# A change to a kernel

A Trainium2 kernel in raw Bass for eight cores. Each change is traced through the code before it is run; then its result is given, and at the end why.

## The inputs

From the reference program:

~~~python
D_MODEL = 1024
BATCH = 8
SEQ = 8192
DEPTH = 1
HEAD_DIM = 64
N_Q_HEADS = 8
N_KV_HEADS = 2
GQA_GROUP = N_Q_HEADS // N_KV_HEADS
D_ATTN = N_Q_HEADS * HEAD_DIM
D_KV = N_KV_HEADS * HEAD_DIM
D_CONV = D_MODEL - D_ATTN
D_MIX = D_ATTN + D_CONV
D_IN = D_ATTN + 2 * D_KV + 3 * D_CONV
WINDOW = 128
BLOCK = 128
CONV_WIDTH = 3
D_FF = 2816
ROPE_THETA = 10000.0
EPS = 1e-6
N_MOD = 6
def setup_inputs(seed: int = 0) -> dict:
    key = jax.random.key(seed)
    ks = jax.random.split(key, 20)
    f32 = jnp.float32
    nrm = lambda k, shape, scale: (jax.random.normal(k, shape, f32) * scale)
    gain = lambda k, shape: 1.0 + 0.05 * jax.random.normal(k, shape, f32)
    L = DEPTH
    return {
        "x": jax.random.normal(ks[0], (BATCH, SEQ, D_MODEL), f32),
        "c": jax.random.normal(ks[1], (BATCH, D_MODEL), f32),
        "positions": jnp.arange(SEQ, dtype=jnp.int32)[None, :]
                     + jax.random.randint(ks[2], (BATCH, 1), 0, 4096, dtype=jnp.int32),
        "ada_w": nrm(ks[3], (L, D_MODEL, N_MOD * D_MODEL), 0.5 * D_MODEL ** -0.5),
        "ada_b": nrm(ks[4], (L, N_MOD * D_MODEL), 0.02),
        "norm1_g": gain(ks[5], (L, D_MODEL)),
        "w_in": nrm(ks[6], (L, D_MODEL, D_IN), D_MODEL ** -0.5),
        "b_in": nrm(ks[7], (L, D_IN), 0.02),
        "conv_w": nrm(ks[8], (L, CONV_WIDTH, D_CONV), CONV_WIDTH ** -0.5),
        "attn_sinks": nrm(ks[9], (L, N_Q_HEADS), 0.5),
        "out_norm_attn_g": gain(ks[10], (L, D_ATTN)),
        "out_norm_conv_g": gain(ks[11], (L, D_CONV)),
        "w_o": nrm(ks[12], (L, D_MIX, D_MODEL), D_MIX ** -0.5),
        "norm2_g": gain(ks[13], (L, D_MODEL)),
        "w_up": nrm(ks[14], (L, D_MODEL, 2 * D_FF), D_MODEL ** -0.5),
        "ffn_conv_w": nrm(ks[15], (L, CONV_WIDTH, D_FF), CONV_WIDTH ** -0.5),
        "ffn_conv_b": nrm(ks[16], (L, D_FF), 0.02),
        "w_down": nrm(ks[17], (L, D_FF, D_MODEL), D_FF ** -0.5),
        "final_norm_g": gain(ks[18], (D_MODEL,)),
    }
~~~

## The kernel

This version passes the check below. Parts that the changes do not touch are left out, as marked.

~~~python
import math
from contextlib import ExitStack
import numpy as np
import concourse.bass as bass
import concourse.mybir as mybir
from concourse.bass_utils import run_bass_kernel_spmd
F32 = mybir.dt.float32
BF16 = mybir.dt.bfloat16
I32 = mybir.dt.int32
AF = mybir.ActivationFunctionType
ALU = mybir.AluOpType
D = 1024
DFF = 2816
NJ = DFF // 128
T = 512
EPS = 1e-6
C1 = 6.28125
C2 = 2 * math.pi - 6.28125
NWI = 2
NWU = 3
NWD = 8
A_KIND = ["q", "q", "q", "q", "k"] + ["xs", "gb", "gc"] * 4
TF = 160.0
TM = 152.0
DELTA = 0.10
MSPAN = 0.84
def staged(n, names, cost):
    for t in range(n + len(names) - 1):
        for s in range(len(names) - 1, -1, -1):
            if 0 <= t - s < n:
                yield names[s], t - s
        yield None, cost
def mixer_order(c):
    yield "rope_a", 0
    yield None, 2.0
    yield "rope_b", 0
    yield None, 2.0
    yield "trig", 0
    yield None, 1.0
    yield "sq1", 0
    yield None, 2.0
    yield "rstd1", 0
    yield None, 2.0
    yield from staged(4, ["xn1", "tr1", "ev1"], 2.5)
    yield from staged(21, ["win", "win_ev", "win_ss"], 2.2)
    yield from staged(5, ["rope_mm", "rope_ev"], 1.8)
    yield "rc0", 0
    yield None, 1.2
    for it in range(2):
        yield "rc1", it
        yield None, 1.2
        yield "rc2", it
        yield None, 1.2
    for cc in range(4):
        yield "ycn", cc
        if cc % 2 == 1:
            yield None, 1.2
    yield from staged(4, ["sc", "pv", "anorm", "ayn", "atr", "aev"], 2.2)
    yield from staged(8, ["wo", "wo_ev"], 2.2)
    yield "sq2", 0
    yield None, 2.0
    yield "rstd2", 0
    yield None, 2.0
    yield from staged(4, ["xn2", "tr2", "ev2"], 2.5)
def ffn_order(c):
    yield from staged(NJ, ["up", "conv", "gate"], 4.3)
    for ph in range(2):
        for j in range(NJ):
            yield "dn", ph * NJ + j
            yield None, 1.1
        for tt in range(4):
            yield "dn_ev", ph * 4 + tt
            if tt % 2 == 1:
                yield None, 1.0
    yield "sq3", 0
    yield None, 1.0
    yield "rstd3", 0
    yield None, 1.0
    for hf in range(2):
        yield "fin", hf
        yield None, 1.0
def schedule(NCH):
# ... lines 83 to 85 left out
    tf = tm = 0.0
# ... lines 87 to 108 left out
def score_tiles(c, qb):
    kbs = (["prev"] if c * 4 + qb > 0 else []) + ["cur"]
    return [(g, kb) for g in range(2) for kb in kbs]
def psum_uses(order):
    count = [0] * 8
    uses = {}
    def use(key, bank):
        uses[key] = (bank, count[bank])
        count[bank] += 1
# ... lines 118 to 122 left out
    for n, c, i in order:
# ... lines 124 to 127 left out
        elif n == "win_ss" and i == 7:
            use(("ss", c, 0), 7)
# ... lines 130 to 137 left out
        elif n in ("atr", "wo"):
# ... lines 139 to 148 left out
def build_nc(S):
    NCH = S // T
    nc = bass.Bass("TRN2", target_bir_lowering=False)
    order = schedule(NCH)
    uses = psum_uses(order)
    def din(name, shape, dt=F32):
        return nc.dram_tensor(name, shape, dt, kind="ExternalInput").ap()
# ... lines 156 to 168 left out
    gattn_d = din("gattn", [1, 512])
    gconv_d = din("gconv", [128, 4])
# ... lines 171 to 180 left out
    out_d = nc.dram_tensor("out", [S, D], F32, kind="ExternalOutput").ap()
    ws_bf = nc.dram_tensor("ws_bf", [9 + NJ, 128, 8 * 256], BF16, kind="Internal").ap()
    wdn_bf = nc.dram_tensor("wdn_bf", [DFF, D], BF16, kind="Internal").ap()
    with ExitStack() as stack:
        def sb(name, shape, dt=F32):
            return stack.enter_context(nc.sbuf_tensor("sb_" + name, shape, dt))
        def sem(name):
            return stack.enter_context(nc.semaphore(name))
        ps = [stack.enter_context(nc.psum_tensor(f"ps{i}", [128, 512], F32)) for i in range(8)]
        psb = [p[:].bitcast(BF16) for p in ps]
        xin = [sb(f"xin{i}", [128, 4, D]) for i in range(2)]
# ... lines 192 to 197 left out
        Wo_sb = sb("Wo_sb", [128, 8, D], BF16)
# ... lines 199 to 209 left out
        yat = sb("yat", [128, 512])
        ynb = [sb(f"ynb{i}", [128, 512], BF16) for i in range(2)]
        xs_sb = [sb(f"xs_sb{i}", [128, T]) for i in range(2)]
        ub = [sb(f"ub{i}", [128, T + 2]) for i in range(2)]
        ucar = sb("ucar", [128, 4, 2])
        cbuf = [sb(f"cbuf{i}", [128, T]) for i in range(2)]
        yconv = sb("yconv", [128, 4, T])
        ysq = [sb(f"ysq{i}", [128, T], BF16) for i in range(2)]
        rstd_c = sb("rstd_c", [128, T])
        rc_v = sb("rc_v", [128, T])
        rc_t = sb("rc_t", [128, T])
        ang, kf, rr, absr = rc_v, rc_t, cbuf[0], cbuf[1]
        yT = sb("yT", [128, 8, T], BF16)
# ... lines 223 to 225 left out
        stt_ = sb("stt_", [128, 24])
        rs_v = sb("rs_v", [128, 24])
        rs_y = sb("rs_y", [128, 24])
        rs_t = sb("rs_t", [128, 24])
        den = sb("den", [128, 8])
        rec = sb("rec", [128, 8])
        junk_m = cbuf[1][:].bitcast(BF16)
        junk_f = a1b[1][:].bitcast(BF16)
# ... lines 234 to 246 left out
        g_b = [fT32[:, 0:1024], fT32[:, 1024:2048]]
        wd_stg = [fT32[:, 2048:3072], fT32[:, 3072:4096]]
        wd_ob = [fT32[:, 4096:4608].bitcast(BF16), fT32[:, 4608:5120].bitcast(BF16)]
        wo_stg = yT[:].rearrange("p k t -> p (k t)").bitcast(F32).rearrange("p (k n) -> p k n", k=2)
        bcol = sb("bcol", [128, 17])
# ... lines 252 to 255 left out
        gattn_b = sb("gattn_b", [128, 512])
        gconv = sb("gconv", [128, 4])
# ... lines 258 to 263 left out
        ones_b = sb("ones_b", [128, 128], BF16)
# ... lines 265 to 268 left out
        ps_full = [sem(f"ps{b}_full") for b in range(8)]
        ps_free = [sem(f"ps{b}_free") for b in range(8)]
        d_small = sem("d_small")
# ... lines 272 to 284 left out
        s_const = sem("dve_const")
        s_adaread = sem("pe_ada_read")
        s_mod = sem("dve_mod")
        s_wo = sem("dve_wo")
        s_wdm = sem("dve_wdown")
        s_rr = sem("dve_rr")
        s_trig = sem("act_trig")
        s_sq = sem("act_sq")
        s_sqa = sem("act_sq_attn")
        s_sq3 = sem("act_sq_final")
        s_xn = sem("dve_xn")
        s_c0 = sem("act_conv0")
        s_ysq = sem("act_ysq")
        s_ss = sem("pe_ss")
        s_qk = sem("dve_qk")
        s_ycn = sem("dve_ycn")
        s_ynb = sem("dve_ynb")
# ... lines 302 to 304 left out
        s_fin = sem("dve_fin")
        v_seq = sem("dve_seq")
        a_seq = sem("act_seq")
        def freed(key):
            b, n = uses[key]
            return ps_free[b], n + 1
        def filled(key):
            b, n = uses[key]
            return ps_full[b], n + 1
        block = stack.enter_context(nc.Block())
        @block.tensor
        def _(e):
            def start_use(key):
                b, n = uses[key]
                if n > 0:
                    e.wait_ge(ps_free[b], n)
                return ps[b], psb[b], ps_full[b]
# ... lines 322 to 340 left out
            for n, c, i in order:
# ... lines 342 to 349 left out
                elif n == "win":
# ... lines 351 to 357 left out
                    for kc in range(8):
# ... lines 359 to 361 left out
                        else:
                            tt = i - 17
                            ins = e.matmul(p[:, 0:128], lhsT=hTm[:, kc, tt * 128:(tt + 1) * 128], rhs=buf[:, kc, 128:256],
                                           start=kc == 0, stop=kc == 7)
                    ins.then_inc(full, 1)
                elif n == "win_ss" and i < 17 and A_KIND[i] == "gc":
                    cc = (i - 5) // 3
                    if cc == 0:
                        start_use(("ss", c, 0))
                    e.wait_ge(s_ysq, 4 * c + cc + 1)
                    ins = e.matmul(ps[7][:, :], lhsT=ones_b[:], rhs=ysq[cc % 2][:], start=cc == 0, stop=cc == 3)
                    ins.then_inc(ps_full[7] if cc == 3 else s_ss, 1)
                elif n == "rope_mm":
                    e.wait_ge(*freed(("win", c, i)))
                    p, _, full = start_use((n, c, i))
                    e.matmul(p[:, :], lhsT=rperm_b[:], rhs=qkraw[:, i, :], start=True, stop=True).then_inc(full, 1)
# ... lines 378 to 414 left out
                elif n == "wo":
                    tt, h = divmod(i, 2)
                    if i == 0:
                        e.wait_ge(s_ycn, 4 * (c + 1))
                        if c == 0:
                            e.wait_ge(s_wo, 4)
                    e.wait_ge(*freed(("atr", c, tt)))
                    p, _, full = start_use((n, c, i))
                    for kc in range(8):
# ... lines 424 to 454 left out
        def _(e):
            na = 0
            e.wait_ge(d_small, 19 * 16)
            e.activation(out=ca[:], in_=ccol[:], func=AF.Silu).then_inc(s_ca, 1)
            e.activation(out=esink[:], in_=sinks_b[:], func=AF.Exp).then_inc(s_ca, 1)
            for n, c, i in order:
                slot = c % 2
# ... lines 462 to 470 left out
                elif n == "sq1":
                    e.wait_ge(s_trig, c + 1)
                    for tt in range(4):
                        if tt % 2 == 0:
                            e.wait_ge(d_x[slot][tt // 2], 16 * (c // 2 + 1))
                        if 8 * c + tt > 0:
                            e.wait_ge(s_sq, 8 * c + tt)
                        e.activation(out=junk_m, in_=xin[slot][:, tt, :], func=AF.Square,
                                     accum_out=stt_[:, tt:tt + 1]).then_inc(s_sq, 1)
                elif n == "sq2":
                    for tt in range(4):
                        e.wait_ge(*freed(("wo", c, 2 * tt)))
                        e.wait_ge(*freed(("wo", c, 2 * tt + 1)))
                        if tt == 0:
                            e.wait_ge(s_sqa, 4 * (c + 1))
                        else:
                            e.wait_ge(s_sq, 8 * c + 4 + tt)
                        e.activation(out=junk_m, in_=xin[slot][:, tt, :], func=AF.Square,
                                     accum_out=stt_[:, 4 + tt:5 + tt]).then_inc(s_sq, 1)
                elif n == "sq3":
                    for tt in range(4):
                        e.wait_ge(*freed(("dn", c, tt)))
                        e.wait_ge(*freed(("dn", c, 4 + tt)))
                        if tt == 0:
                            e.wait_ge(*freed(("val", c, NJ - 1)))
                        else:
                            e.wait_ge(s_sq3, 4 * c + tt)
                        e.activation(out=junk_f, in_=xin[slot][:, tt, :], func=AF.Square,
                                     accum_out=stt_[:, 8 + tt:9 + tt]).then_inc(s_sq3, 1)
                elif n in ("ev1", "ev2"):
                    hT, ac, sh = (hTm, a1c, sh1) if n == "ev1" else (hTf, a2c, sh2)
# ... lines 502 to 510 left out
                elif n == "win_ev" and i < 17:
# ... lines 512 to 525 left out
                    elif kind == "gb":
                        e.wait_ge(*freed(key))
                        e.activation(out=cbuf[cc % 2][:], in_=ub[cc % 2][:, 2:T + 2], func=AF.Copy,
                                     scale=cw[:, cc * 3 + 2:cc * 3 + 3]).then_inc(s_c0, 1)
                    else:
                        e.wait_ge(*freed(key))
                        if cc >= 2:
                            e.wait_ge(s_ss, 3 * c + cc - 1)
                        e.activation(out=ysq[cc % 2][:], in_=yconv[:, cc, :], func=AF.Square).then_inc(s_ysq, 1)
# ... lines 535 to 541 left out
                elif n == "anorm":
                    e.wait_ge(*freed(("pv", c, 2 * i + 1)))
                    e.wait_ge(*freed(("pv", c, 2 * i)))
                    if i > 0:
                        e.wait_ge(s_sqa, 4 * c + i)
                    e.activation(out=junk_m[:, 0:512], in_=yat[:], func=AF.Square,
                                 accum_out=stt_[:, 12 + i:13 + i]).then_inc(s_sqa, 1)
                elif n == "aev":
                    key = ("atr", c, i)
# ... lines 551 to 570 left out
        def _(e):
            nv = 0
            def rsqrt_newton(v, y, t, nv):
                e.wait_ge(v_seq, nv)
                e.tensor_scalar(out=y.bitcast(I32), in0=v.bitcast(I32), scalar1=-0.5, scalar2=1597463007.0,
                                op0=ALU.mult, op1=ALU.add).then_inc(v_seq, 1)
                nv += 1
                for _ in range(2):
                    e.wait_ge(v_seq, nv)
                    e.tensor_tensor(out=t, in0=y, in1=y, op=ALU.mult).then_inc(v_seq, 1)
                    e.wait_ge(v_seq, nv + 1)
                    e.tensor_tensor(out=t, in0=t, in1=v, op=ALU.mult).then_inc(v_seq, 1)
                    e.wait_ge(v_seq, nv + 2)
                    e.tensor_scalar(out=t, in0=t, scalar1=-0.5, scalar2=1.5, op0=ALU.mult, op1=ALU.add).then_inc(v_seq, 1)
                    e.wait_ge(v_seq, nv + 3)
                    e.tensor_tensor(out=y, in0=y, in1=t, op=ALU.mult).then_inc(v_seq, 1)
                    nv += 4
                return nv
            def rstd(col, k, n_inv, nv):
                e.tensor_scalar(out=rs_v[:, col:col + k], in0=stt_[:, col:col + k], scalar1=n_inv, scalar2=EPS,
                                op0=ALU.mult, op1=ALU.add).then_inc(v_seq, 1)
                return rsqrt_newton(rs_v[:, col:col + k], rs_y[:, col:col + k], rs_t[:, col:col + k], nv + 1)
            e.wait_ge(d_small, 19 * 16)
# ... lines 594 to 599 left out
            e.memset(ones_b[:], 1.0)
            e.memset(halfpi[:], math.pi / 2)
            e.memset(ucar[:].rearrange("p a b -> p (a b)"), 0.0)
# ... lines 603 to 625 left out
            e.wait_ge(*freed(("g", 0, 0)))
            e.wait_ge(*freed(("g", 0, 1)))
            for q4 in range(4):
                e.wait_ge(d_wo, 16 * (q4 + 1))
                e.tensor_tensor(out=Wo_sb[:, 2 * q4:2 * q4 + 2, :], in0=wo_stg,
                                in1=g_b[0].unsqueeze(1).broadcast_to([128, 2, D]), op=ALU.mult).then_inc(s_wo, 1)
            e.wait_ge(*freed(("g", 1, 0)))
            e.wait_ge(*freed(("g", 1, 1)))
            for j in range(NJ):
                s = j % 2
# ... lines 636 to 639 left out
            for n, c, i in order:
                slot = sK = c % 2
                if n == "rope_a":
                    e.wait_ge(d_pos, 16 * (c + 1))
                    if c > 0:
                        e.wait_ge(s_ycn, 4 * c)
                    e.tensor_copy(out=kf[:], in_=posi[:]).then_inc(v_seq, 1)
                    e.wait_ge(v_seq, nv + 1)
                    e.tensor_scalar(out=ang[:], in0=kf[:], scalar1=invf[:, 0:1], scalar2=None, op0=ALU.mult).then_inc(v_seq, 1)
# ... lines 649 to 656 left out
                elif n == "rope_b":
# ... lines 658 to 663 left out
                    e.tensor_scalar(out=rr[:], in0=rr[:], scalar1=3.1415925, scalar2=-3.1415925, op0=ALU.min,
                                    op1=ALU.max).then_inc(s_rr, 1)
                elif n in ("rstd1", "rstd2"):
                    w = int(n == "rstd2")
                    e.wait_ge(s_sq, 8 * c + 4 * w + 4)
                    nv = rstd(4 * w, 4, 1.0 / D, nv)
                elif n in ("xn1", "xn2"):
                    w = int(n == "xn2")
                    m = (2 * c + w) * 4 + i
                    e.wait_ge(v_seq, nv)
# ... lines 674 to 707 left out
                elif n == "win_ev" and A_KIND[i] == "gc":
# ... lines 709 to 711 left out
                    e.wait_ge(v_seq, nv)
                    e.wait_ge(*filled(key))
                    e.scalar_tensor_tensor(out=yconv[:, cc, :], in0=ps[b][:, :], scalar=bcol[:, i:i + 1],
                                           in1=cbuf[cc % 2][:], op0=ALU.add, op1=ALU.mult).then_inc(ps_free[b], 1)
                elif n == "rope_ev":
                    key = ("rope_mm", c, i)
# ... lines 718 to 729 left out
                    else:
                        e.tensor_tensor(out=kz[sK][0][0:64, :], in0=t1[0:64, :], in1=t2[0:64, :], op=ALU.add)
                        e.tensor_tensor(out=kz[sK][1][64:128, :], in0=t1[64:128, :], in1=t2[64:128, :],
                                        op=ALU.add).then_inc(s_qk, 1)
                elif n == "rc0":
                    e.wait_ge(*filled(("ss", c, 0)))
                    e.wait_ge(s_rr, c + 1)
                    e.tensor_scalar(out=rc_v[:], in0=ps[7][:, :], scalar1=1.0 / 512, scalar2=EPS, op0=ALU.mult,
                                    op1=ALU.add).then_inc(ps_free[7], 1)
                    e.wait_ge(*freed(("ss", c, 0)))
                    e.tensor_scalar(out=rstd_c[:].bitcast(I32), in0=rc_v[:].bitcast(I32), scalar1=-0.5,
                                    scalar2=1597463007.0, op0=ALU.mult, op1=ALU.add).then_inc(v_seq, 1)
                    nv += 1
                elif n == "rc1":
                    e.wait_ge(v_seq, nv)
                    e.tensor_tensor(out=rc_t[:], in0=rstd_c[:], in1=rstd_c[:], op=ALU.mult).then_inc(v_seq, 1)
                    e.wait_ge(v_seq, nv + 1)
                    e.tensor_tensor(out=rc_t[:], in0=rc_t[:], in1=rc_v[:], op=ALU.mult).then_inc(v_seq, 1)
                    nv += 2
                elif n == "rc2":
                    e.wait_ge(v_seq, nv)
                    e.tensor_scalar(out=rc_t[:], in0=rc_t[:], scalar1=-0.5, scalar2=1.5, op0=ALU.mult,
                                    op1=ALU.add).then_inc(v_seq, 1)
                    e.wait_ge(v_seq, nv + 1)
                    e.tensor_tensor(out=rstd_c[:], in0=rstd_c[:], in1=rc_t[:], op=ALU.mult).then_inc(v_seq, 1)
                    nv += 2
                elif n == "ycn":
                    e.wait_ge(v_seq, nv)
                    e.scalar_tensor_tensor(out=yT[:, 4 + i, :], in0=yconv[:, i, :], scalar=gconv[:, i:i + 1], in1=rstd_c[:],
                                           op0=ALU.mult, op1=ALU.mult).then_inc(s_ycn, 1)
                elif n == "anorm":
# ... lines 761 to 775 left out
                    for g in range(2):
                        b, _ = uses[("pv", c, 2 * i + g)]
                        po = ps[b][:, 0:260].rearrange("p (h d) -> p h d", h=4)
                        e.tensor_tensor(out=yat[:, g * 256:(g + 1) * 256].rearrange("p (h d) -> p h d", h=4),
                                        in0=po[:, :, 0:64],
                                        in1=rec[:, g * 4:(g + 1) * 4].unsqueeze(2).broadcast_to([128, 4, 64]),
                                        op=ALU.mult).then_inc(ps_free[b], 1)
                elif n == "ayn":
                    e.wait_ge(s_sqa, 4 * c + i + 1)
                    nv = rstd(12 + i, 1, 1.0 / 512, nv)
                    if i >= 2:
                        e.wait_ge(*filled(("atr", c, i - 2)))
                    e.wait_ge(v_seq, nv)
                    e.scalar_tensor_tensor(out=ynb[i % 2][:], in0=yat[:], scalar=rs_y[:, 12 + i:13 + i], in1=gattn_b[:],
                                           op0=ALU.mult, op1=ALU.mult).then_inc(s_ynb, 1)
                elif n == "wo_ev":
                    tt, h = divmod(i, 2)
                    key = ("wo", c, i)
                    b, _ = uses[key]
                    e.wait_ge(*filled(key))
                    xc = xin[slot][:, tt, h * 512:(h + 1) * 512]
                    e.tensor_tensor(out=xc, in0=xc, in1=ps[b][:, :], op=ALU.add).then_inc(ps_free[b], 1)
# ... lines 798 to 825 left out
                elif n == "dn_ev":
                    ph, tt = divmod(i, 4)
                    e.wait_ge(*filled(("dn", c, i)))
                    xc = xin[slot][:, tt, ph * 512:(ph + 1) * 512]
                    e.tensor_tensor(out=xc, in0=xc, in1=ps[tt][:, :], op=ALU.add).then_inc(ps_free[tt], 1)
                elif n == "rstd3":
                    e.wait_ge(s_sq3, 4 * (c + 1))
                    nv = rstd(8, 4, 1.0 / D, nv)
                elif n == "fin":
                    e.wait_ge(v_seq, nv)
# ... lines 836 to 839 left out
        def _(e):
            def load_x(c, half):
                t0 = c * T + half * 256
                e.dma_start(out=xin[c % 2][:, half * 2:half * 2 + 2, :],
                            in_=x_d[t0:t0 + 256, :].rearrange("(t p) d -> p t d", p=128)).then_inc(d_x[c % 2][half], 16)
            def load_pos(c):
                e.dma_start(out=posi[:], in_=pos_d[0:1, c * T:(c + 1) * T].partition_broadcast(128)).then_inc(d_pos, 16)
            def ada_piece(v):
                e.dma_start(out=adasb[v % 2], in_=adaw_d[:, v * D:(v + 1) * D].rearrange("(k p) n -> p k n", p=128)
                            ).then_inc(d_ada[v % 2], 16)
            for i in range(3):
                e.dma_start(out=ws_bf[3 * i:3 * i + 3], in_=winl_d[3 * i:3 * i + 3]).then_inc(d_cwi[i], 16)
            ada_piece(0)
            ada_piece(1)
            e.wait_ge(s_adaread, 1)
            ada_piece(2)
            e.wait_ge(s_adaread, 2)
            ada_piece(3)
            e.wait_ge(*filled(("g", 0, 1)))
            ada_piece(4)
            e.wait_ge(s_adaread, 3)
            ada_piece(5)
            for i in range(6):
                j0, j1 = 4 * i, min(NJ, 4 * i + 4)
                e.dma_start(out=ws_bf[9 + j0:9 + j1], in_=wupl_d[j0:j1]).then_inc(d_cwu[i], 16)
            e.wait_ge(*filled(("modc", 0, 0)))
            for half in range(2):
                load_x(0, half)
            load_pos(0)
            if NCH > 1:
                e.wait_ge(*filled(("g", 1, 1)))
                for half in range(2):
                    load_x(1, half)
            for n, c, i in order:
                if n == "trig" and c + 1 < NCH:
                    e.wait_ge(s_rr, c + 1)
                    load_pos(c + 1)
                elif n == "fin":
                    t0 = c * T + i * 256
                    e.wait_ge(s_fin, 4 * c + 2 * (i + 1))
                    e.dma_start(out=out_d[t0:t0 + 256, :].rearrange("(t p) d -> p t d", p=128),
                                in_=xin[c % 2][:, i * 2:(i + 1) * 2, :]).then_inc(d_out[c % 2][i], 16)
                    if c + 2 < NCH:
                        e.wait_ge(d_out[c % 2][i], 16 * (c // 2 + 1))
                        load_x(c + 2, i)
            for s in range(2):
                for h in range(2):
                    if NCH > s:
                        e.wait_ge(d_out[s][h], 16 * ((NCH - s + 1) // 2))
        @block.sync
        def _(e):
            def small(dst, src):
                e.dma_start(out=dst, in_=src).then_inc(d_small, 16)
# ... lines 893 to 900 left out
            small(gattn_b[:], gattn_d[0:1, :].partition_broadcast(128))
            small(gconv[:], gconv_d[:, :])
# ... lines 903 to 926 left out
            def load_wi(k):
                c, p = divmod(k, 9)
                if c == 0:
                    e.wait_ge(d_cwi[p // 3], 16)
                if k >= NWI:
                    c0, p0 = divmod(k - NWI, 9)
                    e.wait_ge(*filled(("win", c0, 20 if p0 == 8 else 2 * p0 + 1)))
                e.dma_start(out=wsi[k % NWI][:], in_=ws_bf[p].rearrange("p (k n) -> p k n", k=8)).then_inc(d_wi[k % NWI], 16)
            def load_wu(k):
                c, j = divmod(k, NJ)
                if c == 0:
                    e.wait_ge(d_cwu[j // 4], 16)
                if k >= NWU:
                    e.wait_ge(*filled(("val", *divmod(k - NWU, NJ))))
                e.dma_start(out=wsu[k % NWU][:], in_=ws_bf[9 + j].rearrange("p (k n) -> p k n", k=8)).then_inc(d_wu[k % NWU], 16)
            def load_wd(k):
                cp, j = divmod(k, NJ)
                c, ph = divmod(cp, 2)
                if k >= NWD:
                    cp0, j0 = divmod(k - NWD, NJ)
                    if j0 < NJ - 1:
                        e.wait_ge(s_wd, cp0 * (NJ - 1) + j0 + 1)
                    else:
                        e.wait_ge(*filled(("dn", cp0 // 2, cp0 % 2 * 4 + 3)))
                e.dma_start(out=wdn[k % NWD][:], in_=wdn_bf[j * 128:(j + 1) * 128, ph * 512:(ph + 1) * 512]
                            ).then_inc(d_wd[k % NWD], 16)
# ... lines 953 to 972 left out
def _host_consts():
# ... lines 974 to 986 left out
    invf = np.tile(inv, 4)[:, None].astype(np.float32)
    return ident, rperm, masks, invf
def _col(v):
    v = np.asarray(v, dtype=np.float32)
    return np.ascontiguousarray(v.reshape(-1, 128).T)
def _prep_shared(ada_w, ada_b, norm1_g, w_in, b_in, conv_w, attn_sinks, out_norm_attn_g, out_norm_conv_g, w_o,
# ... lines 993 to 998 left out
    cols = []
# ... lines 1000 to 1003 left out
    for cc in range(4):
# ... lines 1005 to 1008 left out
    cols = np.array(cols)
# ... lines 1010 to 1012 left out
    bcol = _col(bl[:17 * 128])
# ... lines 1014 to 1027 left out
    return {
# ... lines 1029 to 1038 left out
        "gattn": np.ascontiguousarray(np.asarray(out_norm_attn_g[0], f)[None, :]),
        "gconv": _col(out_norm_conv_g[0]),
# ... lines 1041 to 1051 left out
def run(x, c, positions, shared, n_cores, S):
    nc = build_nc(S)
    in_maps = []
    for b in range(n_cores):
        m = dict(shared)
        m["x"] = np.ascontiguousarray(np.asarray(x[b], np.float32))
        m["pos"] = np.ascontiguousarray(np.asarray(positions[b], np.int32)[None, :])
        m["ccol"] = _col(np.asarray(c[b], np.float32))
        in_maps.append(m)
    res = run_bass_kernel_spmd(nc, in_maps, core_ids=list(range(n_cores)))
    return np.stack([np.asarray(r["out"], np.float32) for r in res.results], axis=0), res
def kernel(x, c, positions, ada_w, ada_b, norm1_g, w_in, b_in, conv_w, attn_sinks, out_norm_attn_g, out_norm_conv_g,
           w_o, norm2_g, w_up, ffn_conv_w, ffn_conv_b, w_down, final_norm_g):
    x = np.asarray(x)
    B, S, _ = x.shape
    shared = _prep_shared(ada_w, ada_b, norm1_g, w_in, b_in, conv_w, attn_sinks, out_norm_attn_g, out_norm_conv_g, w_o,
                          norm2_g, w_up, ffn_conv_w, ffn_conv_b, w_down, final_norm_g)
    out, _ = run(x, np.asarray(c), np.asarray(positions), shared, B, S)
    return out.astype(np.float32)
~~~

## The check

Each version is built for the chip and then run in the instruction-level simulator with its race detector on. The run must end, and the outputs must be finite and agree with the reference within bounds. A version can fail by a data race, a semaphore race, a deadlock, NaN or inf, wrong values, a read of memory that it has not written, or a refusal by the build. The simulator fills memory that was never written with NaN and refuses most reads of bytes that still belong to an earlier tile.

## Change 1, to the kernel above

~~~diff
--- before.py
+++ after.py
@@ -42,19 +42,12 @@
     yield "rstd1", 0
     yield None, 2.0
     yield from staged(4, ["xn1", "tr1", "ev1"], 2.5)
-    yield from staged(21, ["win", "win_ev", "win_ss"], 2.2)
+    yield from staged(21, ["win", "win_ev"], 2.2)
     yield from staged(5, ["rope_mm", "rope_ev"], 1.8)
-    yield "rc0", 0
+    yield "css", 0
     yield None, 1.2
-    for it in range(2):
-        yield "rc1", it
-        yield None, 1.2
-        yield "rc2", it
-        yield None, 1.2
-    for cc in range(4):
-        yield "ycn", cc
-        if cc % 2 == 1:
-            yield None, 1.2
+    yield "rcs", 0
+    yield None, 1.2
     yield from staged(4, ["sc", "pv", "anorm", "ayn", "atr", "aev"], 2.2)
     yield from staged(8, ["wo", "wo_ev"], 2.2)
     yield "sq2", 0
@@ -125,8 +118,8 @@
             use((n, c, i), 4 + i)
         elif n == "win":
             use((n, c, i), ring[i % 3])
-        elif n == "win_ss" and i == 7:
-            use(("ss", c, 0), 7)
+        elif n == "css":
+            use((n, c, 0), 7)
         elif n == "rope_mm":
             use((n, c, i), ring[i % 3])
         elif n == "sc":
@@ -166,8 +159,7 @@
     bv_d = din("bv", [1, 128])
     cw_d = din("cw", [128, 12])
     sinks_d = din("sinks", [1, 8])
-    gattn_d = din("gattn", [1, 512])
-    gconv_d = din("gconv", [128, 4])
+    gcat_d = din("gcat", [128, 8])
     wo_d = din("w_o", [D, D])
     wupl_d = din("w_up_l", [NJ, 128, 8 * 256])
     fcw_d = din("fcw", [128, NJ * 3])
@@ -213,20 +205,15 @@
         ub = [sb(f"ub{i}", [128, T + 2]) for i in range(2)]
         ucar = sb("ucar", [128, 4, 2])
         cbuf = [sb(f"cbuf{i}", [128, T]) for i in range(2)]
-        yconv = sb("yconv", [128, 4, T])
-        ysq = [sb(f"ysq{i}", [128, T], BF16) for i in range(2)]
-        rstd_c = sb("rstd_c", [128, T])
-        rc_v = sb("rc_v", [128, T])
-        rc_t = sb("rc_t", [128, T])
-        ang, kf, rr, absr = rc_v, rc_t, cbuf[0], cbuf[1]
+        ysq = [sb(f"ysq{i}", [128, T], BF16) for i in range(4)]
+        ang, kf, rr, absr = xs_sb[0], xs_sb[1], cbuf[0], cbuf[1]
         yT = sb("yT", [128, 8, T], BF16)
         a1b = [sb(f"a1b{i}", [128, T]) for i in range(2)]
         fT = sb("fT", [128, NJ, T], BF16)
         gcar = sb("gcar", [128, NJ, 2])
         stt_ = sb("stt_", [128, 24])
-        rs_v = sb("rs_v", [128, 24])
         rs_y = sb("rs_y", [128, 24])
-        rs_t = sb("rs_t", [128, 24])
+        rc_i = sb("rc_i", [128, 4])
         den = sb("den", [128, 8])
         rec = sb("rec", [128, 8])
         junk_m = cbuf[1][:].bitcast(BF16)
@@ -253,15 +240,14 @@
         cw = sb("cw", [128, 12])
         sinks_b = sb("sinks_b", [128, 8])
         esink = sb("esink", [128, 8])
-        gattn_b = sb("gattn_b", [128, 512])
-        gconv = sb("gconv", [128, 4])
+        gcat = sb("gcat", [128, 8])
         fcw = sb("fcw", [128, NJ * 3])
         fcb = sb("fcb", [128, NJ])
         gfin_b = sb("gfin_b", [128, D])
         cst_f = a1b[0]
         ident_b = sb("ident_b", [128, 128], BF16)
         rperm_b = sb("rperm_b", [128, 128], BF16)
-        ones_b = sb("ones_b", [128, 128], BF16)
+        inv512 = sb("inv512", [128, 1], BF16)
         invf = sb("invf", [128, 1])
         halfpi = sb("halfpi", [128, 1])
         adasb = [xin[i][:].rearrange("p a b -> p (a b)").bitcast(BF16).rearrange("p (k n) -> p k n", k=8)
@@ -295,14 +281,14 @@
         s_xn = sem("dve_xn")
         s_c0 = sem("act_conv0")
         s_ysq = sem("act_ysq")
-        s_ss = sem("pe_ss")
         s_qk = sem("dve_qk")
-        s_ycn = sem("dve_ycn")
         s_ynb = sem("dve_ynb")
         s_a1 = sem("act_a1")
         s_silu = sem("act_silu")
         s_wd = sem("pe_wdn")
         s_fin = sem("dve_fin")
+        s_rstd = sem("pool_rstd")
+        s_rsa = sem("pool_rstd_attn")
         v_seq = sem("dve_seq")
         a_seq = sem("act_seq")
         def freed(key):
@@ -364,13 +350,14 @@
                             ins = e.matmul(p[:, 0:128], lhsT=hTm[:, kc, tt * 128:(tt + 1) * 128], rhs=buf[:, kc, 128:256],
                                            start=kc == 0, stop=kc == 7)
                     ins.then_inc(full, 1)
-                elif n == "win_ss" and i < 17 and A_KIND[i] == "gc":
-                    cc = (i - 5) // 3
-                    if cc == 0:
-                        start_use(("ss", c, 0))
-                    e.wait_ge(s_ysq, 4 * c + cc + 1)
-                    ins = e.matmul(ps[7][:, :], lhsT=ones_b[:], rhs=ysq[cc % 2][:], start=cc == 0, stop=cc == 3)
-                    ins.then_inc(ps_full[7] if cc == 3 else s_ss, 1)
+                elif n == "css":
+                    e.wait_ge(s_ysq, 4 * (c + 1))
+                    p, _, full = start_use((n, c, 0))
+                    for tt in range(4):
+                        for cc in range(4):
+                            ins = e.matmul(p[:, tt:tt + 1], lhsT=ysq[cc][:, tt * 128:(tt + 1) * 128], rhs=inv512[:],
+                                           start=cc == 0, stop=cc == 3)
+                    ins.then_inc(full, 1)
                 elif n == "rope_mm":
                     e.wait_ge(*freed(("win", c, i)))
                     p, _, full = start_use((n, c, i))
@@ -415,7 +402,7 @@
                 elif n == "wo":
                     tt, h = divmod(i, 2)
                     if i == 0:
-                        e.wait_ge(s_ycn, 4 * (c + 1))
+                        e.wait_ge(*freed(("win", c, 16)))
                         if c == 0:
                             e.wait_ge(s_wo, 4)
                     e.wait_ge(*freed(("atr", c, tt)))
@@ -454,7 +441,7 @@
         @block.scalar
         def _(e):
             na = 0
-            e.wait_ge(d_small, 19 * 16)
+            e.wait_ge(d_small, 18 * 16)
             e.activation(out=ca[:], in_=ccol[:], func=AF.Silu).then_inc(s_ca, 1)
             e.activation(out=esink[:], in_=sinks_b[:], func=AF.Exp).then_inc(s_ca, 1)
             for n, c, i in order:
@@ -475,7 +462,7 @@
                             e.wait_ge(d_x[slot][tt // 2], 16 * (c // 2 + 1))
                         if 8 * c + tt > 0:
                             e.wait_ge(s_sq, 8 * c + tt)
-                        e.activation(out=junk_m, in_=xin[slot][:, tt, :], func=AF.Square,
+                        e.activation(out=junk_m, in_=xin[slot][:, tt, :], func=AF.Square, scale=1.0 / 32,
                                      accum_out=stt_[:, tt:tt + 1]).then_inc(s_sq, 1)
                 elif n == "sq2":
                     for tt in range(4):
@@ -485,7 +472,7 @@
                             e.wait_ge(s_sqa, 4 * (c + 1))
                         else:
                             e.wait_ge(s_sq, 8 * c + 4 + tt)
-                        e.activation(out=junk_m, in_=xin[slot][:, tt, :], func=AF.Square,
+                        e.activation(out=junk_m, in_=xin[slot][:, tt, :], func=AF.Square, scale=1.0 / 32,
                                      accum_out=stt_[:, 4 + tt:5 + tt]).then_inc(s_sq, 1)
                 elif n == "sq3":
                     for tt in range(4):
@@ -495,7 +482,7 @@
                             e.wait_ge(*freed(("val", c, NJ - 1)))
                         else:
                             e.wait_ge(s_sq3, 4 * c + tt)
-                        e.activation(out=junk_f, in_=xin[slot][:, tt, :], func=AF.Square,
+                        e.activation(out=junk_f, in_=xin[slot][:, tt, :], func=AF.Square, scale=1.0 / 32,
                                      accum_out=stt_[:, 8 + tt:9 + tt]).then_inc(s_sq3, 1)
                 elif n in ("ev1", "ev2"):
                     hT, ac, sh = (hTm, a1c, sh1) if n == "ev1" else (hTf, a2c, sh2)
@@ -529,9 +516,7 @@
                                      scale=cw[:, cc * 3 + 2:cc * 3 + 3]).then_inc(s_c0, 1)
                     else:
                         e.wait_ge(*freed(key))
-                        if cc >= 2:
-                            e.wait_ge(s_ss, 3 * c + cc - 1)
-                        e.activation(out=ysq[cc % 2][:], in_=yconv[:, cc, :], func=AF.Square).then_inc(s_ysq, 1)
+                        e.activation(out=ysq[cc][:], in_=yT[:, 4 + cc, :], func=AF.Square).then_inc(s_ysq, 1)
                 elif n == "sc":
                     for k in range(len(score_tiles(c, i))):
                         key = ("sc", c, i * 4 + k)
@@ -544,7 +529,7 @@
                     e.wait_ge(*freed(("pv", c, 2 * i)))
                     if i > 0:
                         e.wait_ge(s_sqa, 4 * c + i)
-                    e.activation(out=junk_m[:, 0:512], in_=yat[:], func=AF.Square,
+                    e.activation(out=junk_m[:, 0:512], in_=yat[:], func=AF.Square, scale=512 ** -0.5,
                                  accum_out=stt_[:, 12 + i:13 + i]).then_inc(s_sqa, 1)
                 elif n == "aev":
                     key = ("atr", c, i)
@@ -570,34 +555,14 @@
         @block.vector
         def _(e):
             nv = 0
-            def rsqrt_newton(v, y, t, nv):
-                e.wait_ge(v_seq, nv)
-                e.tensor_scalar(out=y.bitcast(I32), in0=v.bitcast(I32), scalar1=-0.5, scalar2=1597463007.0,
-                                op0=ALU.mult, op1=ALU.add).then_inc(v_seq, 1)
-                nv += 1
-                for _ in range(2):
-                    e.wait_ge(v_seq, nv)
-                    e.tensor_tensor(out=t, in0=y, in1=y, op=ALU.mult).then_inc(v_seq, 1)
-                    e.wait_ge(v_seq, nv + 1)
-                    e.tensor_tensor(out=t, in0=t, in1=v, op=ALU.mult).then_inc(v_seq, 1)
-                    e.wait_ge(v_seq, nv + 2)
-                    e.tensor_scalar(out=t, in0=t, scalar1=-0.5, scalar2=1.5, op0=ALU.mult, op1=ALU.add).then_inc(v_seq, 1)
-                    e.wait_ge(v_seq, nv + 3)
-                    e.tensor_tensor(out=y, in0=y, in1=t, op=ALU.mult).then_inc(v_seq, 1)
-                    nv += 4
-                return nv
-            def rstd(col, k, n_inv, nv):
-                e.tensor_scalar(out=rs_v[:, col:col + k], in0=stt_[:, col:col + k], scalar1=n_inv, scalar2=EPS,
-                                op0=ALU.mult, op1=ALU.add).then_inc(v_seq, 1)
-                return rsqrt_newton(rs_v[:, col:col + k], rs_y[:, col:col + k], rs_t[:, col:col + k], nv + 1)
-            e.wait_ge(d_small, 19 * 16)
+            e.wait_ge(d_small, 18 * 16)
             e.tensor_copy(out=ident_b[:], in_=cst_f[:, 0:128])
             e.tensor_copy(out=rperm_b[:], in_=cst_f[:, 128:256])
             for i_ in range(2):
                 e.tensor_scalar(out=maskb[i_][:].rearrange("p (h q) -> p h q", h=4),
                                 in0=cst_f[:, 256 + i_ * 128:256 + (i_ + 1) * 128].unsqueeze(1).broadcast_to([128, 4, 128]),
                                 scalar1=-1.0, scalar2=30000.0, op0=ALU.add, op1=ALU.mult)
-            e.memset(ones_b[:], 1.0)
+            e.memset(inv512[:], 1.0 / 512)
             e.memset(halfpi[:], math.pi / 2)
             e.memset(ucar[:].rearrange("p a b -> p (a b)"), 0.0)
             e.memset(gcar[:].rearrange("p a b -> p (a b)"), 0.0)
@@ -627,8 +592,11 @@
             e.wait_ge(*freed(("g", 0, 1)))
             for q4 in range(4):
                 e.wait_ge(d_wo, 16 * (q4 + 1))
-                e.tensor_tensor(out=Wo_sb[:, 2 * q4:2 * q4 + 2, :], in0=wo_stg,
-                                in1=g_b[0].unsqueeze(1).broadcast_to([128, 2, D]), op=ALU.mult).then_inc(s_wo, 1)
+                for k2 in range(2):
+                    kc = 2 * q4 + k2
+                    ins = e.scalar_tensor_tensor(out=Wo_sb[:, kc, :], in0=wo_stg[:, k2, :], scalar=gcat[:, kc:kc + 1],
+                                                 in1=g_b[0], op0=ALU.mult, op1=ALU.mult)
+                ins.then_inc(s_wo, 1)
             e.wait_ge(*freed(("g", 1, 0)))
             e.wait_ge(*freed(("g", 1, 1)))
             for j in range(NJ):
@@ -642,7 +610,7 @@
                 if n == "rope_a":
                     e.wait_ge(d_pos, 16 * (c + 1))
                     if c > 0:
-                        e.wait_ge(s_ycn, 4 * c)
+                        e.wait_ge(*freed(("wo", c - 1, 7)))
                     e.tensor_copy(out=kf[:], in_=posi[:]).then_inc(v_seq, 1)
                     e.wait_ge(v_seq, nv + 1)
                     e.tensor_scalar(out=ang[:], in0=kf[:], scalar1=invf[:, 0:1], scalar2=None, op0=ALU.mult).then_inc(v_seq, 1)
@@ -663,14 +631,11 @@
                     nv += 2
                     e.tensor_scalar(out=rr[:], in0=rr[:], scalar1=3.1415925, scalar2=-3.1415925, op0=ALU.min,
                                     op1=ALU.max).then_inc(s_rr, 1)
-                elif n in ("rstd1", "rstd2"):
-                    w = int(n == "rstd2")
-                    e.wait_ge(s_sq, 8 * c + 4 * w + 4)
-                    nv = rstd(4 * w, 4, 1.0 / D, nv)
                 elif n in ("xn1", "xn2"):
                     w = int(n == "xn2")
                     m = (2 * c + w) * 4 + i
-                    e.wait_ge(v_seq, nv)
+                    if i == 0:
+                        e.wait_ge(s_rstd, 3 * c + w + 1)
                     if m >= 2:
                         cm, wm, tm = (m - 2) // 8, (m - 2) // 4 % 2, (m - 2) % 4
                         e.wait_ge(*filled(("tr2" if wm else "tr1", cm, tm)))
@@ -711,7 +676,7 @@
                     cc = (i - 5) // 3
                     e.wait_ge(v_seq, nv)
                     e.wait_ge(*filled(key))
-                    e.scalar_tensor_tensor(out=yconv[:, cc, :], in0=ps[b][:, :], scalar=bcol[:, i:i + 1],
+                    e.scalar_tensor_tensor(out=yT[:, 4 + cc, :], in0=ps[b][:, :], scalar=bcol[:, i:i + 1],
                                            in1=cbuf[cc % 2][:], op0=ALU.add, op1=ALU.mult).then_inc(ps_free[b], 1)
                 elif n == "rope_ev":
                     key = ("rope_mm", c, i)
@@ -731,32 +696,6 @@
                         e.tensor_tensor(out=kz[sK][0][0:64, :], in0=t1[0:64, :], in1=t2[0:64, :], op=ALU.add)
                         e.tensor_tensor(out=kz[sK][1][64:128, :], in0=t1[64:128, :], in1=t2[64:128, :],
                                         op=ALU.add).then_inc(s_qk, 1)
-                elif n == "rc0":
-                    e.wait_ge(*filled(("ss", c, 0)))
-                    e.wait_ge(s_rr, c + 1)
-                    e.tensor_scalar(out=rc_v[:], in0=ps[7][:, :], scalar1=1.0 / 512, scalar2=EPS, op0=ALU.mult,
-                                    op1=ALU.add).then_inc(ps_free[7], 1)
-                    e.wait_ge(*freed(("ss", c, 0)))
-                    e.tensor_scalar(out=rstd_c[:].bitcast(I32), in0=rc_v[:].bitcast(I32), scalar1=-0.5,
-                                    scalar2=1597463007.0, op0=ALU.mult, op1=ALU.add).then_inc(v_seq, 1)
-                    nv += 1
-                elif n == "rc1":
-                    e.wait_ge(v_seq, nv)
-                    e.tensor_tensor(out=rc_t[:], in0=rstd_c[:], in1=rstd_c[:], op=ALU.mult).then_inc(v_seq, 1)
-                    e.wait_ge(v_seq, nv + 1)
-                    e.tensor_tensor(out=rc_t[:], in0=rc_t[:], in1=rc_v[:], op=ALU.mult).then_inc(v_seq, 1)
-                    nv += 2
-                elif n == "rc2":
-                    e.wait_ge(v_seq, nv)
-                    e.tensor_scalar(out=rc_t[:], in0=rc_t[:], scalar1=-0.5, scalar2=1.5, op0=ALU.mult,
-                                    op1=ALU.add).then_inc(v_seq, 1)
-                    e.wait_ge(v_seq, nv + 1)
-                    e.tensor_tensor(out=rstd_c[:], in0=rstd_c[:], in1=rc_t[:], op=ALU.mult).then_inc(v_seq, 1)
-                    nv += 2
-                elif n == "ycn":
-                    e.wait_ge(v_seq, nv)
-                    e.scalar_tensor_tensor(out=yT[:, 4 + i, :], in0=yconv[:, i, :], scalar=gconv[:, i:i + 1], in1=rstd_c[:],
-                                           op0=ALU.mult, op1=ALU.mult).then_inc(s_ycn, 1)
                 elif n == "anorm":
                     if 4 * c + i > 0:
                         e.wait_ge(s_sqa, 4 * c + i)
@@ -781,20 +720,21 @@
                                         in1=rec[:, g * 4:(g + 1) * 4].unsqueeze(2).broadcast_to([128, 4, 64]),
                                         op=ALU.mult).then_inc(ps_free[b], 1)
                 elif n == "ayn":
-                    e.wait_ge(s_sqa, 4 * c + i + 1)
-                    nv = rstd(12 + i, 1, 1.0 / 512, nv)
+                    e.wait_ge(s_rsa, 4 * c + i + 1)
                     if i >= 2:
                         e.wait_ge(*filled(("atr", c, i - 2)))
-                    e.wait_ge(v_seq, nv)
-                    e.scalar_tensor_tensor(out=ynb[i % 2][:], in0=yat[:], scalar=rs_y[:, 12 + i:13 + i], in1=gattn_b[:],
-                                           op0=ALU.mult, op1=ALU.mult).then_inc(s_ynb, 1)
+                    if i == 0:
+                        e.wait_ge(*freed(("css", c, 0)))
+                    e.tensor_scalar(out=ynb[i % 2][:], in0=yat[:], scalar1=rs_y[:, 12 + i:13 + i],
+                                    scalar2=rc_i[:, i:i + 1], op0=ALU.mult, op1=ALU.mult).then_inc(s_ynb, 1)
                 elif n == "wo_ev":
                     tt, h = divmod(i, 2)
                     key = ("wo", c, i)
                     b, _ = uses[key]
                     e.wait_ge(*filled(key))
                     xc = xin[slot][:, tt, h * 512:(h + 1) * 512]
-                    e.tensor_tensor(out=xc, in0=xc, in1=ps[b][:, :], op=ALU.add).then_inc(ps_free[b], 1)
+                    e.scalar_tensor_tensor(out=xc, in0=ps[b][:, :], scalar=rs_y[:, 16 + tt:17 + tt], in1=xc,
+                                           op0=ALU.mult, op1=ALU.add).then_inc(ps_free[b], 1)
                 elif n == "conv":
                     b, _ = uses[("gate", c, i)]
                     a1 = a1b[i % 2]
@@ -828,11 +768,8 @@
                     e.wait_ge(*filled(("dn", c, i)))
                     xc = xin[slot][:, tt, ph * 512:(ph + 1) * 512]
                     e.tensor_tensor(out=xc, in0=xc, in1=ps[tt][:, :], op=ALU.add).then_inc(ps_free[tt], 1)
-                elif n == "rstd3":
-                    e.wait_ge(s_sq3, 4 * (c + 1))
-                    nv = rstd(8, 4, 1.0 / D, nv)
                 elif n == "fin":
-                    e.wait_ge(v_seq, nv)
+                    e.wait_ge(s_rstd, 3 * c + 3)
                     for tt in (i * 2, i * 2 + 1):
                         e.scalar_tensor_tensor(out=xin[slot][:, tt, :], in0=xin[slot][:, tt, :], scalar=rs_y[:, 8 + tt:9 + tt],
                                                in1=gfin_b[:], op0=ALU.mult, op1=ALU.mult).then_inc(s_fin, 1)
@@ -874,6 +811,34 @@
                 if n == "trig" and c + 1 < NCH:
                     e.wait_ge(s_rr, c + 1)
                     load_pos(c + 1)
+                elif n in ("rstd1", "rstd2", "rstd3"):
+                    w = int(n[-1]) - 1
+                    if w < 2:
+                        e.wait_ge(s_sq, 8 * c + 4 * w + 4)
+                        if c > 0:
+                            e.wait_ge(s_xn, 8 * (c - 1) + 4 * w + 4)
+                    else:
+                        e.wait_ge(s_sq3, 4 * (c + 1))
+                        if c > 0:
+                            e.wait_ge(s_fin, 4 * c)
+                    e.tensor_scalar(out=rs_y[:, 4 * w:4 * w + 4], in0=stt_[:, 4 * w:4 * w + 4], scalar1=EPS, scalar2=-0.5,
+                                    op0=ALU.add, op1=ALU.pow).then_inc(s_rstd, 1)
+                elif n == "rcs":
+                    key = ("css", c, 0)
+                    b, _ = uses[key]
+                    e.wait_ge(*filled(key))
+                    if c > 0:
+                        e.wait_ge(*freed(("wo", c - 1, 7)))
+                    e.tensor_scalar(out=rs_y[:, 16:20], in0=ps[b][:, 0:4], scalar1=EPS, scalar2=-0.5,
+                                    op0=ALU.add, op1=ALU.pow)
+                    e.tensor_scalar(out=rc_i[:], in0=ps[b][:, 0:4], scalar1=EPS, scalar2=0.5,
+                                    op0=ALU.add, op1=ALU.pow).then_inc(ps_free[b], 1)
+                elif n == "ayn":
+                    e.wait_ge(s_sqa, 4 * c + i + 1)
+                    if c > 0:
+                        e.wait_ge(s_ynb, 4 * (c - 1) + i + 1)
+                    e.tensor_scalar(out=rs_y[:, 12 + i:13 + i], in0=stt_[:, 12 + i:13 + i], scalar1=EPS, scalar2=-0.5,
+                                    op0=ALU.add, op1=ALU.pow).then_inc(s_rsa, 1)
                 elif n == "fin":
                     t0 = c * T + i * 256
                     e.wait_ge(s_fin, 4 * c + 2 * (i + 1))
@@ -898,8 +863,7 @@
             small(bv_b[:], bv_d[0:1, :].partition_broadcast(128))
             small(cw[:], cw_d[:, :])
             small(sinks_b[:], sinks_d[0:1, :].partition_broadcast(128))
-            small(gattn_b[:], gattn_d[0:1, :].partition_broadcast(128))
-            small(gconv[:], gconv_d[:, :])
+            small(gcat[:], gcat_d[:, :])
             small(fcw[:], fcw_d[:, :])
             small(fcb[:], fcb_d[:, :])
             small(gfin_b[:], gfin_d[0:1, :].partition_broadcast(128))
@@ -1036,8 +1000,7 @@
         "bv": bv,
         "cw": cwl,
         "sinks": np.ascontiguousarray(np.asarray(attn_sinks[0], f)[None, :]),
-        "gattn": np.ascontiguousarray(np.asarray(out_norm_attn_g[0], f)[None, :]),
-        "gconv": _col(out_norm_conv_g[0]),
+        "gcat": _col(np.concatenate([np.asarray(out_norm_attn_g[0], f), np.asarray(out_norm_conv_g[0], f)])),
         "w_o": np.ascontiguousarray(np.asarray(w_o[0], f)),
         "w_up_l": w_up_l,
         "fcw": fcw,
~~~

### Trace

**1. Hunks in order.**
- `mixer_order`: drops `win_ss`, `rc0`, `rc1`, `rc2`, `ycn`; adds `css`, `rcs`.
- `psum_uses`: one use of bank 7 per chunk under key `("css", c, 0)`.
- Inputs: `gattn` and `gconv` become `gcat` [128, 8].
- SBUF: drops `yconv`, `rstd_c`, `rc_v`, `rc_t`, `rs_v`, `rs_t`; `ysq` becomes four; adds `rc_i` [128, 4]; `ang, kf` move to `xs_sb`; `ones_b` becomes `inv512` [128, 1].
- Semaphores: `s_ss`, `s_ycn` go; `s_rstd`, `s_rsa` come.
- PE: 16 one-column matmuls in `css`; `wo` waits on `freed(("win", c, 16))`.
- ACT: `d_small` at 18*16; squares carry a scale; the conv square reads `yT`.
- DVE: Newton code removed; `Wo_sb` gets `gcat`; `rope_a`, `xn1/xn2`, `win_ev` gc, `ayn`, `wo_ev`, `fin` change.
- The DMA-issuing block gains `tensor_scalar` work for `rstd1..3`, `rcs`, `ayn`.
- Sync and host: load and supply `gcat`.

**2. Small loads.** `small(gattn_b...)` and `small(gconv...)` go and `small(gcat...)` arrives, so 19 becomes 18. Both waits printed in the diff read `18 * 16`. The host returns `"gcat"` from 512 + 512 values through `_col`, giving [128, 8]. Columns 0..3 are attention and 4..7 conv, which matches `kc = 2 * q4 + k2` and yT rows 4 + cc. The count agrees.

**3. `Wo_sb`.** For q4 = 0, kc = 0, 1; for q4 = 3, kc = 6, 7. The second instruction of each pair carries `s_wo`, giving 4 in all, as `e.wait_ge(s_wo, 4)` expects. Does the first of a pair need its own increment? Vector instructions run through one strict FIFO queue and the skill's DRAIN account starts the next one when the pipe is empty, so the later completion covers it. `wo_stg[:, k2, :]` is [128, 1024], as is `g_b[0]`. Closed.

**4. `css` on PE.** For tt = 0..3 and cc = 0..3, the output is `p[:, tt:tt + 1]` with K = 128, M = 128, N = 1. `start` at tt = 1 clears the bank's written bits, but column 0's group has already finished and only bits are cleared, not data. The groups run one after another, so no open sum is lost. `ysq` and `inv512` are both BF16, and 1/512 is exact there. The increment sits on the last matmul, and matmuls complete in program order. Values are a mean of squares. Sound.

**5. `ysq` and `yT` reuse.** Can ACT overwrite `ysq[cc]` for chunk 1 while PE reads chunk 0's? ACT first waits on `freed(key)` of the chunk-1 gc use. DVE frees that only after `filled(key)`, from a PE matmul issued after chunk 0's `css` in the chunk's mixer order. The same chain orders DVE's write of `yT[:, 4 + cc, :]` behind chunk 0's `wo` matmuls. ACT's read of `yT` follows `freed(key)`, whose increment is on that write. `wo` waits for `freed(("win", c, 16))`, the write of cc = 3, with cc = 0..2 earlier on DVE. Closed.

**6. `ang`, `kf` in `xs_sb`.** `rope_a` at c > 0 waits on `freed(("wo", c - 1, 7))`, past that chunk's uses of `xs_sb`. Later ACT writes of `xs_sb` come after its `sq1` wait on `s_trig`. The lines linking `trig` to `s_rr` are left out, so that link is not guessed at.

**7. Which engine is the block with `load_x`?** Its decorator is not printed. It issues `e.dma_start(out=ws_bf[3 * i:3 * i + 3], in_=winl_d[...])`, where `ws_bf` is BF16; `w_up_l`, declared by `din` with its default F32, feeds `ws_bf[9 + j0...]` in the same way. A casting DMA belongs to GpSimd alone, by the Trainium skill's DMA page. The other blocks are tensor, scalar, vector and sync, and the new semaphores are named `pool_rstd` and `pool_rstd_attn`. So `e` there is GpSimd.

**8. New GpSimd operands in SBUF.** For `rstd1..3`, `in0=stt_[:, 4 * w:4 * w + 4]` and `out=rs_y[...]` are F32 SBUF, [128, 4], partition-local. For w = 0, c = 0 the wait is `s_sq` at 4, after four ACT accumulators. `ayn` reads one column after `s_sqa` at 4c + i + 1. The memory is legal for these. Whether `ALU.pow` is accepted there, the Trainium skill does not say.

**9. `rcs` on GpSimd.** The lines are `e.tensor_scalar(out=rs_y[:, 16:20], in0=ps[b][:, 0:4], scalar1=EPS, scalar2=-0.5, ...)` and `e.tensor_scalar(out=rc_i[:], in0=ps[b][:, 0:4], ...)`. `b` comes from `uses[("css", c, 0)]`, so b = 7, and `ps[7]` is made by `nc.psum_tensor`. Is a GpSimd read of PSUM legal? The Trainium skill's PSUM page says that GpSimd has no read or write port to PSUM, and that any GpSimd op with a PSUM operand fails the compiler back end's verifier. `order` holds `rcs` once per chunk unless the left-out `schedule` drops stages, and `wo_ev` needs its result, so the two instructions exist from chunk 0. No DVE or ACT copy moves the four columns to SBUF first. This is a static fault in the instruction, independent of timing.

**10. `s_rstd` as one counter.** `xn1` waits 3c + 1, `xn2` 3c + 2, `fin` 3c + 3. In one-chunk-after-another order, c = 0 gives 1, 2, 3 and c = 1 gives 4, 5, 6. If chunk 1's `rstd1` is placed before chunk 0's `rstd3`, the third increment is the wrong one and `fin` of chunk 0 could pass early. `TF`, `TM` and `MSPAN` suggest that mixer and FFN are interleaved, but `schedule` is partly left out. This stays open as a possible fault.

**11. `ayn` and `wo_ev` values.** `ynb` is multiplied by the attention rstd and by the conv rms `rc_i`; `wo_ev` then multiplies by the conv rstd `rs_y[:, 16 + tt]`. The attention part is left with its rstd and the conv part gains its own, with gains folded into `Wo_sb`. The arithmetic is consistent. `ayn` at i = 0 waits on `freed(("css", c, 0))`, on the second `rcs` instruction. The first carries no increment, so `rs_y[:, 16:20]` rests on per-core order in GpSimd, and its reader `wo_ev` comes after that wait on the same engine.

**12. Weighing.** The certain fault is step 9: GpSimd instructions take PSUM bank 7 as an input, which the hardware rules bar and the build checks before any simulated instruction runs. Step 10's counter ranks below it, since it depends on unseen order and would show only in the run. The forecast is a refusal by the build.

Verdict before the run: the build refuses it (chance of passing: 4 in 100).

### Result

The version was refused by the build.

~~~text
AssertionError: tensor_scalar on nc.gpsimd: op0=add and op1=pow must each be one of bypass, add, subtract, mult, max, min, is_equal, is_gt, is_ge, is_le, is_lt, the Pool engine's TENSOR_SCALAR op set (neuron-cc: NCC_IXCG966 "Instruction engine check failed (Pool)"; a bit-vector op pair is a Vector-engine-only form there, NCC_IBIR766). not_equal and the bit-vector ops run on nc.vector.tensor_scalar; divide, pow, mod and abs_max on neither engine's tensor_scalar
  line 1032, in kernel: out, _ = run(x, np.asarray(c), np.asarray(positions), shared, B, S)
  line 1016, in run: nc = build_nc(S)
  line 776, in build_nc: @block.gpsimd
  line 824, in _: e.tensor_scalar(out=rs_y[:, 4 * w:4 * w + 4], in0=stt_[:, 4 * w:4 * w + 4], scalar1=EPS, scalar2=-0.5,
~~~

## Trying a fix

The message stops at the first GpSimd `tensor_scalar`, the `rstd1..3` one: `op0=add` passes, but `op1=pow` is outside the Pool set and is refused on `nc.vector` too. The same slip stands twice in `rcs` and once in `ayn`. One repair takes the reciprocal root from mult and add: the bit seed and two Newton steps from before, kept on GpSimd, each waiting for the last. `rcs` also reads PSUM there, so in this patch VectorE copies the four columns first, and `rc_i` becomes v times its reciprocal root. `s_rstd` counts three stages in one row; mixer and FFN of different chunks likely interleave, so `fin` could count chunk 1's `rstd1` as chunk 0's `rstd3`. The third stage needs its own semaphore.

~~~diff
--- before.py
+++ after.py
@@ -214,4 +214,7 @@
         stt_ = sb("stt_", [128, 24])
         rs_y = sb("rs_y", [128, 24])
+        rs_v = sb("rs_v", [128, 4])
+        rs_t = sb("rs_t", [128, 4])
+        rc_v = sb("rc_v", [128, 4])
         rc_i = sb("rc_i", [128, 4])
         den = sb("den", [128, 8])
@@ -290,4 +293,7 @@
         s_rstd = sem("pool_rstd")
         s_rsa = sem("pool_rstd_attn")
+        s_rs3 = sem("pool_rstd_final")
+        s_rcs = sem("pool_rstd_conv")
+        g_seq = sem("pool_seq")
         v_seq = sem("dve_seq")
         a_seq = sem("act_seq")
@@ -636,5 +642,5 @@
                     m = (2 * c + w) * 4 + i
                     if i == 0:
-                        e.wait_ge(s_rstd, 3 * c + w + 1)
+                        e.wait_ge(s_rstd, 2 * c + w + 1)
                     if m >= 2:
                         cm, wm, tm = (m - 2) // 8, (m - 2) // 4 % 2, (m - 2) % 4
@@ -697,4 +703,10 @@
                         e.tensor_tensor(out=kz[sK][1][64:128, :], in0=t1[64:128, :], in1=t2[64:128, :],
                                         op=ALU.add).then_inc(s_qk, 1)
+                elif n == "rcs":
+                    key = ("css", c, 0)
+                    b, _ = uses[key]
+                    e.wait_ge(*filled(key))
+                    e.tensor_scalar(out=rc_v[:], in0=ps[b][:, 0:4], scalar1=1.0, scalar2=EPS, op0=ALU.mult,
+                                    op1=ALU.add).then_inc(ps_free[b], 1)
                 elif n == "anorm":
                     if 4 * c + i > 0:
@@ -725,5 +737,5 @@
                         e.wait_ge(*filled(("atr", c, i - 2)))
                     if i == 0:
-                        e.wait_ge(*freed(("css", c, 0)))
+                        e.wait_ge(s_rcs, c + 1)
                     e.tensor_scalar(out=ynb[i % 2][:], in0=yat[:], scalar1=rs_y[:, 12 + i:13 + i],
                                     scalar2=rc_i[:, i:i + 1], op0=ALU.mult, op1=ALU.mult).then_inc(s_ynb, 1)
@@ -770,5 +782,5 @@
                     e.tensor_tensor(out=xc, in0=xc, in1=ps[tt][:, :], op=ALU.add).then_inc(ps_free[tt], 1)
                 elif n == "fin":
-                    e.wait_ge(s_rstd, 3 * c + 3)
+                    e.wait_ge(s_rs3, c + 1)
                     for tt in (i * 2, i * 2 + 1):
                         e.scalar_tensor_tensor(out=xin[slot][:, tt, :], in0=xin[slot][:, tt, :], scalar=rs_y[:, 8 + tt:9 + tt],
@@ -808,4 +820,27 @@
                 for half in range(2):
                     load_x(1, half)
+            gq = 0
+            def step(ins, gq):
+                ins.then_inc(g_seq, 1)
+                e.wait_ge(g_seq, gq + 1)
+                return gq + 1
+            def rsqrt(v, y, t, gq):
+                gq = step(e.tensor_scalar(out=y.bitcast(I32), in0=v.bitcast(I32), scalar1=-0.5, scalar2=1597463007.0,
+                                          op0=ALU.mult, op1=ALU.add), gq)
+                for it in range(2):
+                    gq = step(e.tensor_tensor(out=t, in0=y, in1=y, op=ALU.mult), gq)
+                    gq = step(e.tensor_tensor(out=t, in0=t, in1=v, op=ALU.mult), gq)
+                    gq = step(e.tensor_scalar(out=t, in0=t, scalar1=-0.5, scalar2=1.5, op0=ALU.mult, op1=ALU.add), gq)
+                    ins = e.tensor_tensor(out=y, in0=y, in1=t, op=ALU.mult)
+                    if it == 0:
+                        gq = step(ins, gq)
+                return ins, gq
+            def rstd(col, k, done, count, gq):
+                gq = step(e.tensor_scalar(out=rs_v[:, 0:k], in0=stt_[:, col:col + k], scalar1=1.0, scalar2=EPS,
+                                          op0=ALU.mult, op1=ALU.add), gq)
+                ins, gq = rsqrt(rs_v[:, 0:k], rs_y[:, col:col + k], rs_t[:, 0:k], gq)
+                ins.then_inc(done, 1)
+                e.wait_ge(done, count)
+                return gq
             for n, c, i in order:
                 if n == "trig" and c + 1 < NCH:
@@ -822,22 +857,21 @@
                         if c > 0:
                             e.wait_ge(s_fin, 4 * c)
-                    e.tensor_scalar(out=rs_y[:, 4 * w:4 * w + 4], in0=stt_[:, 4 * w:4 * w + 4], scalar1=EPS, scalar2=-0.5,
-                                    op0=ALU.add, op1=ALU.pow).then_inc(s_rstd, 1)
+                    if w < 2:
+                        gq = rstd(4 * w, 4, s_rstd, 2 * c + w + 1, gq)
+                    else:
+                        gq = rstd(8, 4, s_rs3, c + 1, gq)
                 elif n == "rcs":
-                    key = ("css", c, 0)
-                    b, _ = uses[key]
-                    e.wait_ge(*filled(key))
+                    e.wait_ge(*freed(("css", c, 0)))
                     if c > 0:
                         e.wait_ge(*freed(("wo", c - 1, 7)))
-                    e.tensor_scalar(out=rs_y[:, 16:20], in0=ps[b][:, 0:4], scalar1=EPS, scalar2=-0.5,
-                                    op0=ALU.add, op1=ALU.pow)
-                    e.tensor_scalar(out=rc_i[:], in0=ps[b][:, 0:4], scalar1=EPS, scalar2=0.5,
-                                    op0=ALU.add, op1=ALU.pow).then_inc(ps_free[b], 1)
+                    ins, gq = rsqrt(rc_v[:], rs_y[:, 16:20], rs_t[:, 0:4], gq)
+                    gq = step(ins, gq)
+                    e.tensor_tensor(out=rc_i[:], in0=rc_v[:], in1=rs_y[:, 16:20], op=ALU.mult).then_inc(s_rcs, 1)
+                    e.wait_ge(s_rcs, c + 1)
                 elif n == "ayn":
                     e.wait_ge(s_sqa, 4 * c + i + 1)
                     if c > 0:
                         e.wait_ge(s_ynb, 4 * (c - 1) + i + 1)
-                    e.tensor_scalar(out=rs_y[:, 12 + i:13 + i], in0=stt_[:, 12 + i:13 + i], scalar1=EPS, scalar2=-0.5,
-                                    op0=ALU.add, op1=ALU.pow).then_inc(s_rsa, 1)
+                    gq = rstd(12 + i, 1, s_rsa, 4 * c + i + 1, gq)
                 elif n == "fin":
                     t0 = c * T + i * 256
~~~

No `pow` and no PSUM operand is left on GpSimd, and each counter now has one fixed order of increments. VectorE frees the `css` use of bank 7 once per chunk, as the count expects, and `s_rcs` covers both conv factors before `ayn`. The new risks are the int32 seed on GpSimd, whose acceptance there is unproven, and an ordering in left-out lines that leaned on removed waits. Three semaphores and 48 bytes per partition fit inside what the change released. Passing is more likely than not. Chance of passing: 70 in 100.

The patched version passed the check.

The pass confirms that the build accepts the int32 bit seed and both Newton steps on GpSimd and that they run in the simulator; the patched version was not run on a chip. The patch cures the fault for the check, but gives up the one-instruction roots and puts a bank 7 read back on VectorE. Splitting `s_rstd` leans on the left-out `schedule`, and no run tested it alone. "Three semaphores" did not "fit inside what the change released": `s_ss` and `s_ycn` went, `s_rstd` and `s_rsa` came, so none were spare.

## Why change 1 failed

The rule comes from the message: GpSimd's `tensor_scalar` takes both operators from a printed list, and neither engine's form takes `pow`. Change 1 gives `op1=ALU.pow` to GpSimd's `tensor_scalar`, and the build stops at the first such call. Before the change the roots used only mult and add, on the Vector engine. The PSUM operand of `rcs` breaks a separate rule, from the Trainium skill's PSUM page; before, `rc0` read that bank on the Vector engine. How the build would have treated `rcs` was not run.

On a chip. The build refuses this version, so no program exists and nothing reaches a chip.

The trace in hindsight. The trace forecast the right outcome by a cause other than the one reported: step 9's PSUM read in `rcs`. The call refused was the `rstd` one, whose operands are all in SBUF.

Step 8 stood on that line and left `ALU.pow` open. The result settles that doubt.

Step 12 is wrong to single out step 9 in "The certain fault is step 9", and it leaves step 8's open operator out of the weighing, although that operator pair stands in four calls.

Step 9's fault is supported by the skill page but was not run; the patched version lacks it.

Step 10 rested on the left-out `schedule`. The result does not test it; the patched version keeps `s_rstd` for the first two stages and gives the third `s_rs3`.

To carry over. When arithmetic moves to GpSimd `tensor_scalar`, check each of `op0` and `op1` against that engine's allowed set, and check PSUM operands separately. An operator left open should be weighed at the first call that uses it.
